# A change to a kernel

A Trainium2 kernel in raw Bass. Each change is traced through the code before it is run; then its result is given, and at the end why.

## The inputs

From the reference program:

~~~python
D_MODEL = 1024
BATCH = 1
SEQ = 512
DEPTH = 2
GRID_W = 64
CTX_LEN = 256
N_EVEN = (DEPTH + 1) // 2
N_ODD = DEPTH // 2
EPS = 1e-6
ML_HEADS = 4
ML_DK = 64
ML_DV = 128
ML_CHUNK = 64
SC_WIDTH = D_MODEL // 2
CONV_K = 3
HYB_SIZES = (ML_HEADS * ML_DK, ML_HEADS * ML_DK, ML_HEADS * ML_DV, ML_HEADS * ML_DV, 4 * ML_HEADS, SC_WIDTH, SC_WIDTH, SC_WIDTH)
HYB_IN = sum(HYB_SIZES)
HYB_OUT = ML_HEADS * ML_DV + SC_WIDTH
ATT_HEADS = 16
KV_HEADS = 4
HEAD_DIM = 64
ATT_IN = (ATT_HEADS + 2 * KV_HEADS) * HEAD_DIM
Q_BLOCK = 128
ROPE_THETA = 10000.0
MLP_HIDDEN = 4 * D_MODEL
MEM_LEN = 256
ROPE_THETA_2 = 500000.0
MLA_HEADS = 8
MLA_NOPE = 64
MLA_ROPE = 32
MLA_V = 64
MLA_Q_LORA = 384
MLA_KV_LORA = 256
DIFF_HEADS = 8
DIFF_D = 64
DIFF_ROT = DIFF_D // 4
MEM_HEADS = 4
MEM_HD = 128
N_BRANCH = 3
D_FF = 4 * D_MODEL
DEEPNORM_ALPHA = (2 * DEPTH) ** 0.25
DEEPNORM_BETA = (8 * DEPTH) ** -0.25
LN_EPS = 1e-5
MLA_OUT = MLA_HEADS * MLA_V
DIFF_QK = DIFF_HEADS * 2 * DIFF_D
def setup_inputs(seed=0):
    out = dict(first_inputs(seed))
    for name, value in second_inputs(seed + 1).items():
        if name != "x":
            out[name + "_2"] = value
    return out
def setup_inputs(seed=0):
    import zlib
    import numpy as np
    out = dict(_drawn_inputs(seed))
    spreads = {}
    factors = {'mlstm_norm_g': 5.931,
     'q_norm_g': 8.0,
     'k_norm_g': 8.0,
     'b_gate_2': 8.0,
     'mla_q_norm_2': 8.0,
     'mla_kv_norm_2': 8.0,
     'mla_w_uq_2': 3.527,
     'diff_lambda_2': 5.394,
     'diff_subln_2': 8.0}
    for name, (base, spread) in spreads.items():
        noise = np.random.default_rng([zlib.crc32(name.encode()), seed]).standard_normal(out[name].shape)
        drawn = base * np.exp(spread * noise) if base else spread * noise
        out[name] = __import__('jax').numpy.asarray(drawn.astype(out[name].dtype))
    for name, factor in factors.items():
        out[name] = (out[name] * factor).astype(out[name].dtype)
    return out
~~~

## The kernel

This version passes the check below. Parts that the changes do not touch are left out, as marked.

~~~python
from contextlib import ExitStack, contextmanager
import concourse.bass as bass
from concourse import mybir
F32, F32R, I32 = mybir.dt.float32, mybir.dt.float32r, mybir.dt.int32
ACT, ALU, AXX, AXXY = mybir.ActivationFunctionType, mybir.AluOpType, mybir.AxisListType.X, mybir.AxisListType.XY
P = 128
D, KT = 1024, 8
CTX, SEQ = 256, 512
TOK = CTX + SEQ
HALF = TOK // 2
X0 = CTX
EPS, LN_EPS = 1e-6, 1e-5
# ... lines 13 to 20 left out
QUARTERS = 4
# ... lines 22 to 26 left out
class Count:
    def __init__(self, credit=0):
        self.base, self.k = credit, 0
    def next(self, n=1):
        self.k += n
        return self.base + self.k
# ... lines 33 to 37 left out
        self.scored, self.exps_done, self.maxima_ready, self.combined = Count(), Count(), Count(), Count()
        self.high_done, self.low_ready, self.raw_done, self.turned_ready = Count(), Count(), Count(), Count()
        self.operands_ready, self.values_ready = Count(), Count()
        self.output_done, self.roots_done, self.diag_ready, self.scaled = Count(), Count(), Count(), Count()
class Tiles:
    def __init__(self, done, entered, free=None):
        self.done, self.entered, self.free = done, entered, free
# ... lines 45 to 49 left out
    def take(self, pe):
        b, uses = self.reserve()
        pe.wait_ge(self.free[b], uses)
        return b
    def look(self, eng):
        b = self.at % 4
        self.at += 1
        eng.wait_ge(self.done, self.count.next())
        return b
    def skip(self, n=1):
        self.at += n
        self.count.next(n)
@contextmanager
def repeat(eng, trips, tiles, n_tiles, counts=(), chain=None):
# ... lines 64 to 72 left out
    tiles.at = 0
# ... lines 74 to 85 left out
    tiles.at = 0
    for (c, s), (b, k) in zip(pairs, starts):
        c.base, c.k = b, k + trips * s
def build(nc, a, out, n_blocks, extra):
    with ExitStack() as ctx:
        def sb(name, shape, dt=F32):
            return ctx.enter_context(nc.sbuf_tensor(name, shape, dt))
        def sem(name):
            return ctx.enter_context(nc.semaphore(name))
        psum = ctx.enter_context(nc.psum_tensor("psum", [P, 8, 512], F32))
        X = sb("X", [P, KT, TOK])
        Hh, Hl = sb("Hh", [P, KT, TOK], F32R), sb("Hl", [P, KT, TOK], F32R)
        Gh, Gl = sb("Gh", [P, KT, TOK], F32R), sb("Gl", [P, KT, TOK], F32R)
        raw = sb("raw", [P, 2, WORDS])
        Wh, Wl = sb("Wh", [P, 2, WORDS], F32R), sb("Wl", [P, 2, WORDS], F32R)
        M = sb("M", [P, 4096])
# ... lines 102 to 107 left out
        S0, S1 = sb("S0", [P, 512]), sb("S1", [P, 512])
        tab = sb("tab", [P, 4 * SEQ])
        const = sb("const", [P, CONST_COLS])
        ident, ones, bones, rot0, rot1, rot2 = (const[:, i * P:(i + 1) * P] for i in range(6))
# ... lines 112 to 121 left out
        soft = sb("soft", [P, 12])
# ... lines 123 to 126 left out
        w_landed = [sem("w_landed0"), sem("w_landed1")]
        w_high, w_low = sem("w_high"), sem("w_low")
        tile_done = sem("tile_done")
        bank_free = [sem(f"bank_free{b}") for b in range(4)]
        acc_done, acc_free = sem("acc_done"), sem("acc_free")
        handed, hand_free = sem("handed"), sem("hand_free")
        v_chain, a_chain = sem("v_chain"), sem("a_chain")
        for_pe, for_act = sem("for_pe"), sem("for_act")
        consts_loaded = sem("consts_loaded")
        loaded, layer_loaded, stored = sem("loaded"), sem("layer_loaded"), sem("stored")
        masks_loaded = sem("masks_loaded")
        ada_landed = [sem(f"ada_landed{s}") for s in range(4)]
        stage_landed = [sem(f"stage_landed{s}") for s in range(ADA_SLOTS)]
        ada_used, ada_summed = sem("ada_used"), sem("ada_summed")
        x_final, loops_entered = sem("x_final"), sem("loops_entered")
        layer_used, rows_done, sines = sem("layer_used"), sem("rows_done"), sem("sines")
        scored, exps_done, maxima_ready, combined = sem("scored"), sem("exps_done"), sem("maxima_ready"), sem("combined")
        high_done, low_ready, raw_done, turned_ready = sem("high_done"), sem("low_ready"), sem("raw_done"), sem("turned_ready")
# ... lines 145 to 150 stand in the diff
        head_values_high, head_values_ready = sem("head_values_high"), sem("head_values_ready")
        head_high, head_summed = sem("head_high"), sem("head_summed")
        block = ctx.enter_context(nc.Block())
        ada_read = []
        started_at = {"first": [], "latent": []}
        names = dict(locals())
        pe_program(nc, block, names, n_blocks)
        @block.sync
        def _(sp):
            sp.dma_start(vec[:], a["vec"]).then_inc(consts_loaded, 16)
            sp.dma_start(const[:], a["const"]).then_inc(consts_loaded, 16)
            for n in range(ADA_FIRST):
                if n == 4:
                    for dst, src in ((X[:, :, 0:CTX], a["ctxT"].rearrange("(k p) t -> p k t", p=P)),
                                     (X[:, :, X0:TOK], a["xT"].rearrange("(k p) t -> p k t", p=P))):
# ... lines 166 to 190 left out
            for k in range(KT):
                sp.wait_ge(x_final, 3 * KT + k + 1)
                sp.dma_start(out[k * P:(k + 1) * P, :], X[:, k, X0:TOK]).then_inc(stored, 16)
# ... lines 194 to 197 left out
def pool_program(nc, block, v, n_blocks):
    raw, Wh, Wl, stage, soft = (v[n] for n in ("raw", "Wh", "Wl", "stage", "soft"))
    @block.gpsimd
    def _(pool):
        converted, shares = [0], Count()
# ... lines 203 to 207 left out
        def low_blocks(until):
            while converted[0] < until:
                n = converted[0]
                if n % 2 == 0 and until - n >= 4:
                    with pool.Fori(n // 2, until // 2) as i:
                        for s in range(2):
                            low_block(2 * i + s, s)
                    converted[0] = until // 2 * 2
                else:
# ... lines 217 to 229 stand in the diff
            s, j = n % 16 % 3, n % 2
            for c in range(2):
                e = stage[:, s, c * SEQ:(c + 1) * SEQ]
                pool.tensor_scalar(e, e, soft[:, 4 * j + 2 + c:4 * j + 3 + c], None, ALU.mult).then_inc(v["combined"], 1)
        low_blocks(n_blocks)
VEC, LVEC = {}, {}
# ... lines 236 to 247 left out
        lo, hi = max(t0, p0), min(t0 + n, p0 + pn)
# ... lines 249 to 260 left out
def hybrid_scratch(v):
    M = v["M"]
    return [M[:, i * TOK:(i + 1) * TOK] for i in (1, 2, 3)] + [M[:, 3328:4096]]
def gate_rows(v, d):
    M = v["M"]
# ... lines 266 to 272 left out
def latent_scratch(v):
    M = v["M"]
    kv, kv_sq, q_sq = ([M[:, t * SEQ:(t + 1) * SEQ] for t in ts] for ts in ((0, 1), (2, 3), (4, 5, 6)))
    return kv, kv_sq, q_sq, M[:, 7 * SEQ:8 * SEQ], v["sc"][:, 48:52], v["sc"][:, 52:56]
def layer_norm_scratch(v):
    M, sc = v["M"], v["sc"]
    scaled = [M[:, i * SEQ:(i + 1) * SEQ] for i in range(KT)]
# ... lines 280 to 282 left out
def norm_scratch(v, at):
    M = v["M"]
# ... lines 285 to 293 left out
def act_program(nc, block, v, n_blocks, extra):
    X, M, hand, raw, Wh, psum, vec, lvec, sc, tab = (v[n] for n in ("X", "M", "hand", "raw", "Wh", "psum", "vec", "lvec", "sc", "tab"))
    S0, S1, D32 = v["S0"], v["S1"], v["D32"]
    handed, hand_free, a_chain, for_act = v["handed"], v["hand_free"], v["a_chain"], v["for_act"]
    @block.scalar
    def _(act):
        tiles = Tiles(v["tile_done"], v["loops_entered"])
# ... lines 301 to 303 left out
        def next_weights():
# ... lines 305 to 307 left out
            act.activation(Wh[:, s], raw[:, s], ACT.Copy).then_inc(v["w_high"], 1)
# ... lines 309 to 328 left out
        def head_begun():
            nonlocal point
            for j, (t0, n) in enumerate(ALL_SEGS):
                b = tiles.look(act)
                act.activation(v["Gh"][0:64, 7, t0:t0 + n], psum[0:64, b, 0:n], ACT.Copy, scale=0.125).then_inc(v["head_high"], 1)
                act.activation(v["Kh"][0:64, t0:t0 + n], psum[64:128, b, 0:n], ACT.Copy).then_inc(v["head_high"], 1)
# ... lines 335 to 369 left out
        def shifted_layer_norm(bcol, residual, followed=True):
# ... lines 371 to 374 left out
            for k in range(KT):
                act.wait_ge(for_act, wants.next())
                bias = v["lvec"][:, bcol + k:bcol + k + 1]
# ... lines 378 to 388 left out
        def shifted_rms(segs, layer, which, at=1024):
# ... lines 390 to 397 left out
            scaled = norm_scratch(v, at)
# ... lines 399 to 454 left out
        for tt in range(6):
# ... lines 456 to 479 left out
        for h in range(ML_HEADS):
# ... lines 481 to 486 left out
            for group, n in ((0, CTX), (1, SEQ)):
                tiles.skip(2)
                for step, (kt, dirs) in enumerate(ML_KEYS[group]):
                    act.wait_ge(for_act, wants.next())
                    for d in dirs:
                        lo, hi, dg = ml_range(group, kt, d)
                        S, j = (S0, 0) if d == "f" else (S1, 1)
                        bias = dict(bias=v["acol"][:, j, kt, h:h + 1])
# ... lines 495 to 528 left out
        diff_counts = DiffCounts()
# ... lines 530 to 546 left out
        act.sem_inc(v["exps_done"], 2)
# ... lines 548 to 552 left out
def second_act(act, v, tiles, used, used_centred, give, from_bank, loop, l, mlp, shifted_layer_norm, wants,
               next_weights, diff_counts):
    lvec, sc, psum = v["lvec"], v["sc"], v["psum"]
    def gate_from(b, i, m):
        at = LVEC["b_gate"] + i * KT + m
        from_bank(b, SEQ, ACT.Sigmoid, bias=lvec[:, at:at + 1])
    def gate(i, m):
        gate_from(used(), i, m)
    def high_sums(ms):
        act.wait_ge(v["for_act"], wants.next())
        for m in ms:
            act.activation(v["Gh"][:, m, X0:TOK], v["M"][:, m * SEQ:(m + 1) * SEQ], ACT.Copy).then_inc(v["high_done"], 1)
# ... lines 565 to 576 left out
    kv, kv_sq, q_sq, _, _, _ = latent_scratch(v)
    act.wait_ge(v["layer_loaded"], 64 + 16 * l)
    def latent_queries(t):
# ... lines 580 to 582 left out
        act.activation(q_sq[t], psum[:, b, :], ACT.Square).then_inc(v["handed"], 1)
# ... lines 584 to 590 left out
    from_bank(tiles.look(act), 4, ACT.Sqrt, scale=1.0 / 256, bias=sc[:, 60:61])
# ... lines 592 to 600 left out
    diff_act(act, v, tiles, next_weights, gate_from, diff_counts)
    branch(1, False, True)
    memory_act(act, v, tiles, next_weights, gate, diff_counts)
# ... lines 604 to 611 left out
def attention_views(v):
    flat = v["stage"].rearrange("p s c -> p (s c)")
    exps = [flat[:, 1536 * s:1536 * (s + 1)] for s in range(2)]
    k32, k2 = v["tab"][:, 0:TOK], v["tab"][:, TOK:2 * TOK]
    M = v["M"]
    q_raw, q_sq = ([M[:, (t + j) * SEQ:(t + j + 1) * SEQ] for j in range(2)] for t in (2, 4))
# ... lines 618 to 624 stand in the diff
def attention_act(act, v, tiles, next_weights, counts):
# ... lines 626 to 649 stand in the diff
            c = slice(j * HALF, (j + 1) * HALF)
            act.activation(k32[:, c], psum[:, b, 0:HALF], ACT.Copy)
            act.activation(k2[:, c], psum[:, b, 0:HALF], ACT.Square).then_inc(v["raw_done"], 1)
        next_weights()
    def queries(t):
        b = tiles.look(act)
        act.activation(q_raw[t], psum[:, b, :], ACT.Copy, scale=vec[:, VEC["qg"]:VEC["qg"] + 1])
        act.activation(q_sq[t], psum[:, b, :], ACT.Square).then_inc(v["raw_done"], 1)
        next_weights()
    def values():
        for j in range(2):
            b = tiles.look(act)
            act.activation(v_raw[:, j * HALF:(j + 1) * HALF], psum[:, b, 0:HALF], ACT.Copy).then_inc(v["raw_done"], 1)
        next_weights()
    def root(n):
        b = tiles.look(act)
        act.activation(roots[:, 0:n], psum[:, b, 0:n], ACT.Sqrt, scale=1.0 / 64, bias=v["sc"][:, 60:61]).then_inc(v["roots_done"], 1)
    def high_keys():
        act.activation(Kh[:], k32, ACT.Copy).then_inc(v["high_done"], 1)
    def high_queries(t):
        act.activation(Qh[:], q_raw[t], ACT.Copy).then_inc(v["high_done"], 1)
    def high_values():
        for c, n in ((0, 4), (4, 2)):
            b = tiles.look(act)
            act.activation(Vh[:, c:c + n, :], psum[:, b, 0:n * P].rearrange("p (k d) -> p k d", d=P), ACT.Copy).then_inc(v["high_done"], 1)
# ... lines 675 to 726 left out
def latent_act(act, v, tiles, from_bank, next_weights, gate_from, gate, counts):
    psum, X, stage, soft, S0 = (v[n] for n in ("psum", "X", "stage", "soft", "S0"))
    root_q = latent_scratch(v)[4]
    Hh, Gh, Kh, Qh, Vh = (v[n] for n in ("Hh", "Gh", "Kh", "Qh", "Vh"))
    def exps(n):
# ... lines 732 to 736 left out
        last.then_inc(v["exps_done"], 1)
    def raw_queries():
        b = tiles.look(act)
        act.activation(S0[0:96, :], psum[0:96, b, :], ACT.Copy, scale=96 ** -0.5).then_inc(v["raw_done"], 1)
    def keys_and_raw_values(head):
        b = tiles.look(act)
        r = 4 + 2 * (head % 2)
        act.activation(Kh[0:64, 0:SEQ], psum[0:64, b, :], ACT.Copy).then_inc(v["high_done"], 1)
        act.activation(X[:, r:r + 2, 0:CTX], psum[:, b, :].rearrange("p (a t) -> p a t", t=CTX), ACT.Copy).then_inc(v["raw_done"], 1)
    def high_queries():
        act.wait_ge(v["turned_ready"], counts.turned_ready.next())
        act.activation(Qh[0:96, :], S0[0:96, :], ACT.Copy).then_inc(v["high_done"], 1)
    def high_values():
        b = tiles.look(act)
        act.activation(Vh[:, 0:4, :], psum[:, b, :].rearrange("p (a d) -> p a d", d=P), ACT.Copy).then_inc(v["high_done"], 1)
    def high_weights(qt):
        b = tiles.look(act)
        act.activation(Hh[:, qt // 2:KT:2, qt % 2 * P:(qt % 2 + 1) * P], psum[:, b, :].rearrange("p (a q) -> p a q", q=P),
                       ACT.Copy).then_inc(v["high_done"], 1)
    def high_output(head):
        b = tiles.look(act)
        rows = slice(64 * (head % 2), 64 * (head % 2) + 64)
        act.activation(Gh[rows, head // 2, X0:TOK], psum[64:128, b, :], ACT.Copy).then_inc(v["high_done"], 1)
# ... lines 760 to 764 left out
    def high_twin(c):
        act.wait_ge(v["turned_ready"], counts.turned_ready.next())
        act.activation((Qh[:], Kh[:, 0:SEQ])[c].rearrange("p (a t) -> p a t", t=CTX), X[:, 2 * c:2 * c + 2, 0:CTX],
                       ACT.Copy).then_inc(v["high_done"], 1)
    take_twin(0, 64 ** -0.5)
    raw_queries()
    from_bank(tiles.look(act), 4, ACT.Sqrt, scale=1.0 / 384, bias=v["sc"][:, 60:61])
# ... lines 772 to 777 left out
        more, before = h < 7, h > 0
# ... lines 779 to 803 left out
def diff_act(act, v, tiles, next_weights, gate_from, counts):
    psum, X, stage, soft, S0, S1 = (v[n] for n in ("psum", "X", "stage", "soft", "S0", "S1"))
    Hh, Gh, Kh, Qh, Vh = (v[n] for n in ("Hh", "Gh", "Kh", "Qh", "Vh"))
    def halves(x):
        return x.rearrange("p (a t) -> p a t", t=CTX)
    def exps(n):
        s, j = n % 3, n % 2
        act.wait_ge(v["maxima_ready"], counts.maxima_ready.next())
        for c in range(2):
            last = act.activation(stage[:, s, c * SEQ:(c + 1) * SEQ], psum[:, 4 + 2 * j + c, :], ACT.Exp,
                                  bias=soft[:, 4 * j + c:4 * j + c + 1], accum_out=soft[:, 4 * j + 2 + c:4 * j + 3 + c])
# ... lines 815 to 835 left out
    def output():
        b = tiles.look(act)
        act.activation(S0[:], psum[:, b, :], ACT.Copy)
        act.activation(S1[:], psum[:, b, :], ACT.Square).then_inc(v["output_done"], 1)
# ... lines 840 to 846 left out
        more, before = h < 7, h > 0
# ... lines 848 to 890 left out
def memory_act(act, v, tiles, next_weights, gate, counts):
    psum, X, stage, soft, sc = (v[n] for n in ("psum", "X", "stage", "soft", "sc"))
    Hh, Gh, Kh, Qh, Vh = (v[n] for n in ("Hh", "Gh", "Kh", "Qh", "Vh"))
    def exps(h):
        for i in range(2):
            act.wait_ge(v["maxima_ready"], counts.maxima_ready.next())
            for a in range(2):
                c, q = 4 * (h % 2) + 2 * i + a, 2 * i + a
                last = act.activation(stage[:, h % 3, q * CTX:(q + 1) * CTX], psum[:, 4 + 2 * (h % 2) + i, a * CTX:(a + 1) * CTX], ACT.Exp,
                                      bias=soft[:, c:c + 1], accum_out=sc[:, 20 + c:21 + c])
        last.then_inc(v["exps_done"], 1)
    def high(dst, src):
        act.activation(dst, src, ACT.Copy).then_inc(v["high_done"], 1)
# ... lines 904 to 941 left out
def pe_program(nc, block, v, n_blocks):
    Hh, Hl, Gh, Gl, Wh, Wl = (v[n] for n in ("Hh", "Hl", "Gh", "Gl", "Wh", "Wl"))
    Ph, Pl, Qh, Ql, Kh, Kl, Vh, Vl = (v[n] for n in ("Ph", "Pl", "Qh", "Ql", "Kh", "Kl", "Vh", "Vl"))
    psum, S0, S1, M, tab, diag, onesr = (v[n] for n in ("psum", "S0", "S1", "M", "tab", "diag", "onesr"))
    ones, bones, ident, rot0, rot1, rot2 = (v[n] for n in ("ones", "bones", "ident", "rot0", "rot1", "rot2"))
    @block.tensor
    def _(pe):
        tiles = Tiles(v["tile_done"], v["loops_entered"], v["bank_free"])
        n_block, low, ready, acc = [0], Count(2 * QUARTERS), Count(), Count()
        repeated = [0]
        def blocks_started():
            return n_block[0] + repeated[0]
# ... lines 954 to 983 left out
            mm.then_inc(v["tile_done"], 1)
        def project_block(act, segs, per_k=None, ks=range(KT)):
# ... lines 986 to 988 left out
        def project_first(*segs_of):
# ... lines 990 to 1000 left out
                            mm.then_inc(v["tile_done"], 1)
        def exact(dst_rows, n, lhsT, rhs):
            b = tiles.take(pe)
            pe.matmul(psum[0:dst_rows, b, 0:n], lhsT, rhs, start=True, stop=True).then_inc(v["tile_done"], 1)
# ... lines 1005 to 1022 left out
                column_sums(tiles.take(pe), 0, S0).then_inc(v["tile_done"], 1)
# ... lines 1024 to 1034 left out
            column_sums(b, 12, last_squares(v)).then_inc(v["tile_done"], 1)
# ... lines 1036 to 1050 left out
            mm.then_inc(v["tile_done"], 1)
# ... lines 1052 to 1065 left out
                        mm.then_inc(v["tile_done"], 1)
        def back(segs, beside=None):
# ... lines 1068 to 1090 left out
        def ada_products(q):
            b = tiles.take(pe)
            for j in range(2):
# ... lines 1094 to 1103 left out
                for k in range(KT):
                    rows = slice(32 * (k % 4), 32 * (k % 4) + 32)
# ... lines 1106 to 1110 left out
                    mm.then_inc(v["tile_done"], 1)
# ... lines 1112 to 1118 left out
            mm.then_inc(v["tile_done"], 1)
# ... lines 1120 to 1142 left out
                    mm.then_inc(v["tile_done"], 1)
# ... lines 1144 to 1168 left out
        for h in range(ML_HEADS):
# ... lines 1170 to 1184 left out
                        head_spread(tiles.take(pe), j, v["tile_done"])
# ... lines 1186 to 1189 left out
                head_sums(tiles.take(pe), v["tile_done"])
# ... lines 1191 to 1197 left out
            for group, g0, n in ((0, 0, CTX), (1, X0, SEQ)):
# ... lines 1199 to 1203 left out
                def values(kt, d, count):
# ... lines 1205 to 1211 left out
                    c, first, last = slice(lo, hi), d not in started, count
# ... lines 1213 to 1223 left out
                            True, True).then_inc(v["tile_done"], 1)
# ... lines 1225 to 1241 left out
                mm.then_inc(v["tile_done"], 1)
# ... lines 1243 to 1254 left out
        for part in parts:
            output_part((3,), *part)
        ada(point)
        for m in range(2, KT):
            project_block(G, ALL_SEGS)
        rms_stats(ALL_SEGS)
# ... lines 1261 to 1267 stand in the diff
        rms_stats(X_SEGS)
        mlp(X_SEGS)
        for l in range(2):
            _, kv_sq, q_sq, kv_diag, _, _ = latent_scratch(v)
            def square_sums(squares):
                wait_ready()
                column_sums(tiles.take(pe), 0, squares).then_inc(v["tile_done"], 1)
            if l == 0:
                project_first(X_SEGS)
                project_block(H, X_SEGS)
            else:
                project_first(X_SEGS, X_SEGS)
            project_block(H, X_SEGS)
            square_sums(kv_sq[0])
            project_block(H, X_SEGS)
            wait_ready()
            exact(96, SEQ, rot1[0:96, 0:96], S0[0:96, :])
# ... lines 1285 to 1288 left out
            exact(P, 2, ones[0:64, :], v["sc"][0:64, 16:18])
            project_block(H, X_SEGS)
            project_block(H, X_SEGS)
            wait_ready()
            cq = [tuple(g[:, 4 + t, X0:TOK] for g in G) for t in range(3)]
            latent_pe(pe, v, tiles, weights, project_block, mm3, exact, cq, n_block, lambda: square_sums(q_sq[0]), diff_counts, blocks_started)
            tools = tiles, weights, project, project_block, wait_ready, mm3, psum, v["tile_done"]
            branch(pe, tools, H, G, True, lambda: None)
            last_spread = diff_pe(pe, v, tiles, weights, project_block, mm3, exact, diff_counts)
            branch(pe, tools, H, G, False, last_spread)
            memory_pe(pe, v, tiles, project_block, mm3, diff_counts)
            branch(pe, tools, H, G, True, lambda: None)
            for m in range(KT):
                project_block(G, X_SEGS, per_k=1 if m == 0 else 0, ks=OUT_ORDER)
                centre(m)
# ... lines 1304 to 1318 stand in the diff
            pe.wait_ge(v["operands_ready"], counts.operands_ready.next())
        for c in range(2):
            k = slice(c * HALF, (c + 1) * HALF)
            for i, (x, y) in enumerate(((Qh, Kh), (Qh, Kl), (Ql, Kh))):
                for a in range(2):
                    rows = slice(64 * a, 64 * a + 64)
                    mm = pe.matmul(psum[:, 4 + 2 * a + c, 0:HALF], x[rows, q], y[rows, k], start=i == 0, stop=i == 2)
                    if i == 2:
                        mm.then_inc(v["scored"], 1)
# ... lines 1328 to 1342 stand in the diff
        dst = psum[:, b, :].rearrange("p (a q) -> p a q", a=2)
        for kt in range(6):
            w = [g[:, 2 * kt:2 * kt + 2, 0:CTX] if kt < 4 else p[:, kt - 4, :].rearrange("p (a q) -> p a q", a=2)
                 for g, p in zip(G, (Ph, Pl))]
            mm = mm3(dst, (Vh[:, kt, :], Vl[:, kt, :]), w, kt == 0, kt == 5)
        mm.then_inc(v["tile_done"], 1)
    def keys():
        project_block(H, ALL_SEGS)
    def queries():
        project_block(H, X_SEGS)
# ... lines 1353 to 1363 left out
        mm.then_inc(v["tile_done"], 1)
# ... lines 1365 to 1369 left out
    def rotated_keys():
        pe.wait_ge(v["keys_scaled"], keys_scaled.next())
# ... lines 1372 to 1374 left out
    def turned_values():
        pe.wait_ge(v["raw_done"], counts.raw_done.next(2))
        for c, n in ((0, 4), (4, 2)):
            b = tiles.take(pe)
            for i in range(n):
                mm = pe.transpose(psum[:, b, i * P:(i + 1) * P], v_raw[:, (c + i) * P:(c + i + 1) * P], ident)
            mm.then_inc(v["tile_done"], 1)
    project_first(ALL_SEGS, X_SEGS)
# ... lines 1383 to 1388 left out
    square_sums(1)
    turned_values()
    for g in range(4):
        more = g < 3
        for u in range(8):
# ... lines 1394 to 1402 stand in the diff
                rotated_queries(1)
                if more:
                    keys()
            if u == 1 and g == 2:
                turned_values()
            if more:
# ... lines 1409 to 1414 left out
                    queries()
                if u == 5:
                    rotated_keys()
                if u == 6:
                    rotated_queries(0)
# ... lines 1420 to 1428 stand in the diff
    Ph, Pl, Wh, Wl = (v[n] for n in ("Ph", "Pl", "Wh", "Wl"))
    def scores(n):
        j = n % 2
        v["started_at"]["latent"].append(blocks_started())
        pe.wait_ge(v["exps_done"], counts.exps_done.next())
        for c in range(2):
            q = slice((2 * j + c) * P, (2 * j + c + 1) * P)
            mm3(psum[:, 4 + 2 * j + c, :], (Qh[0:96, q], Ql[0:96, q]), (Kh[0:96, 0:SEQ], Kl[0:96, 0:SEQ]),
                True, True).then_inc(v["scored"], 1)
    def queries():
# ... lines 1439 to 1442 left out
        for k in range(3):
            mm = mm3(psum[0:96, b, :], (uq[0][:, k], uq[1][:, k]), cq[k], k == 0, k == 2)
        mm.then_inc(v["tile_done"], 1)
# ... lines 1446 to 1454 left out
        mm.then_inc(v["tile_done"], 1)
    def turned_values(head):
        b = tiles.take(pe)
        for tt in range(4):
            mm = pe.transpose(psum[:, b, tt * P:(tt + 1) * P], X[:, 4 + 2 * (head % 2) + tt // 2, tt % 2 * P:(tt % 2 + 1) * P], ident)
        mm.then_inc(v["tile_done"], 1)
    def turned_weights(n):
        for c in range(2):
            b = tiles.take(pe)
            pe.wait_ge(v["combined"], counts.combined.next())
# ... lines 1465 to 1467 left out
            mm.then_inc(v["tile_done"], 1)
    def output():
        b = tiles.take(pe)
        pe.wait_ge(v["values_ready"], counts.values_ready.next())
        pe.wait_ge(v["low_ready"], counts.low_ready.next())
        dst = psum[:, b, :].rearrange("p (a t) -> p a t", a=2)
        for kt in range(4):
            mm = mm3(dst, (Vh[:, kt, :], Vl[:, kt, :]), tuple(x[:, 2 * kt:2 * kt + 2, 0:CTX] for x in (Hh, Hl)), kt == 0, kt == 3)
        mm.then_inc(v["tile_done"], 1)
# ... lines 1477 to 1486 left out
        more, before = h < 7, h > 0
# ... lines 1488 to 1511 left out
def diff_pe(pe, v, tiles, weights, project_block, mm3, exact, counts):
    psum, X, stage, S1, diag = (v[n] for n in ("psum", "X", "stage", "S1", "diag"))
    Hh, Hl, Qh, Ql, Kh, Kl, Vh, Vl = (v[n] for n in ("Hh", "Hl", "Qh", "Ql", "Kh", "Kl", "Vh", "Vl"))
    ones, ident, rot2 = v["ones"], v["ident"], v["rot2"]
    def scores(n):
        j, q = n % 2, slice(n % 4 * P, (n % 4 + 1) * P)
        pe.wait_ge(v["exps_done"], counts.exps_done.next())
        for i, (x, y) in enumerate(((Qh, Kh), (Qh, Kl), (Ql, Kh))):
            for c in range(2):
                rows = slice(64 * c, 64 * c + 64)
# ... lines 1522 to 1524 left out
    def turned_weights(n, b=None):
        b = tiles.take(pe) if b is None else b
        pe.wait_ge(v["combined"], counts.combined.next())
        for kt in range(4):
            mm = pe.transpose(psum[:, b, kt * P:(kt + 1) * P], stage[:, n % 3, kt * P:(kt + 1) * P], ident)
        mm.then_inc(v["tile_done"], 1)
# ... lines 1531 to 1536 left out
        for tt in range(4):
            mm = pe.transpose(psum[:, b, tt * P:(tt + 1) * P], X[:, 6 + tt // 2, tt % 2 * P:(tt % 2 + 1) * P], ident)
        mm.then_inc(v["tile_done"], 1)
    def output():
        b = tiles.take(pe)
        pe.wait_ge(v["values_ready"], counts.values_ready.next())
        pe.wait_ge(v["low_ready"], counts.low_ready.next())
        dst = psum[:, b, :].rearrange("p (a t) -> p a t", a=2)
        for kt in range(4):
            mm = mm3(dst, (Vh[:, kt, :], Vl[:, kt, :]), tuple(x[:, 2 * kt:2 * kt + 2, 0:CTX] for x in (Hh, Hl)), kt == 0, kt == 3)
        mm.then_inc(v["tile_done"], 1)
# ... lines 1548 to 1552 left out
        mm.then_inc(v["tile_done"], 1)
# ... lines 1554 to 1567 left out
        mm.then_inc(v["tile_done"], 1)
# ... lines 1569 to 1573 left out
        for tt in range(2):
            mm = pe.transpose(psum[:, b, tt * P:(tt + 1) * P], X[:, 6, tt * P:(tt + 1) * P], ident)
        mm.then_inc(v["tile_done"], 1)
# ... lines 1577 to 1580 left out
            pe.matmul(psum[:, b, :], ones, diag[:].rearrange("p b q -> p (b q)"), start=True, stop=True).then_inc(v["tile_done"], 1)
        return issue
    for h in range(8):
        more, before = h < 7, h > 0
# ... lines 1585 to 1613 left out
def memory_pe(pe, v, tiles, project_block, mm3, counts):
    psum, X, stage, ident = (v[n] for n in ("psum", "X", "stage", "ident"))
# ... lines 1616 to 1633 left out
            mm.then_inc(v["tile_done"], 1)
    def output(h):
        b = tiles.take(pe)
        pe.wait_ge(v["values_ready"], counts.values_ready.next())
        pe.wait_ge(v["low_ready"], counts.low_ready.next())
        dst = psum[:, b, :].rearrange("p (a t) -> p a t", a=2)
        for kt in range(2):
            at = 4 * (h % 2) + 2 * kt
            mm = mm3(dst, (Vh[:, kt, :], Vl[:, kt, :]), tuple(x[:, at:at + 2, 0:CTX] for x in H), kt == 0, kt == 1)
        mm.then_inc(v["tile_done"], 1)
# ... lines 1644 to 1646 left out
        for tt in range(2):
            mm = pe.transpose(psum[:, b, tt * P:(tt + 1) * P], X[:, 6, tt * P:(tt + 1) * P], ident)
        mm.then_inc(v["tile_done"], 1)
# ... lines 1650 to 1666 left out
def branch(pe, tools, H, G, paired, between=None):
    tiles, weights, project, project_block, wait_ready, mm3, psum, tile_done = tools
    for m in range(0, KT, 2):
# ... lines 1670 to 1675 left out
        if begun:
# ... lines 1677 to 1679 left out
            def half(w, j):
# ... lines 1681 to 1702 left out
def dve_program(nc, block, v, a, out):
    X, M, tab, hand, psum, S0, S1 = (v[n] for n in ("X", "M", "tab", "hand", "psum", "S0", "S1"))
    Hh, Hl, Gh, Gl, Kh, Kl, Qh, Ql, Vh, Vl, Ph, Pl = (v[n] for n in ("Hh", "Hl", "Gh", "Gl", "Kh", "Kl", "Qh", "Ql", "Vh", "Vl", "Ph", "Pl"))
    vec, lvec, mod, sc, ident, ones, diag, acol = (v[n] for n in ("vec", "lvec", "mod", "sc", "ident", "ones", "diag", "acol"))
# ... lines 1707 to 1709 left out
    def _(dve):
        tiles = Tiles(v["tile_done"], v["loops_entered"])
# ... lines 1712 to 1714 left out
        def do(ins):
            ins.then_inc(chain_sem, 1)
            dve.wait_ge(chain_sem, chain.next())
        def tt(dst, x, y, op):
            do(dve.tensor_tensor(dst, x, y, op))
# ... lines 1720 to 1731 left out
        def take(n, p=slice(0, P)):
            dve.wait_ge(v["handed"], took.next())
            s = slot[0] % 2
            slot[0] += 1
            return hand[p, s, 0:n]
        def give_back():
            dve.sem_inc(v["hand_free"], 1)
        def look():
            b = tiles.look(dve)
            return b
        def free(b):
            dve.sem_inc(v["bank_free"][b], 1)
        def tt_last(b, dst, x, y, op):
            dve.tensor_tensor(dst, x, y, op).then_inc(v["bank_free"][b], 1)
# ... lines 1746 to 1768 left out
        def rms(segs, layer, which, at=1024):
# ... lines 1770 to 1785 left out
            for k in range(KT + 1):
                if k < KT:
                    for lo, hi, c in parts:
                        if k == 0:
                            dve.wait_ge(v["spread_done"], spread.next())
                        last = dve.scalar_tensor_tensor(out=T[k % 3][:, lo:hi], in0=X[:, k, lo:hi], scalar=A[:, 8 * c + k:8 * c + k + 1],
                                                        in1=psum[:, 5 - c, 0:hi - lo], op0=ALU.mult, op1=ALU.mult)
                    last.then_inc(v["for_act"], 1)
                if k > 0:
                    dve.wait_ge(v["handed"], took.next())
                    for lo, hi, c in parts:
                        last = dve.scalar_tensor_tensor(out=Hl[:, k - 1, lo:hi], in0=T[(k - 1) % 3][:, lo:hi],
# ... lines 1798 to 1838 left out
        def layer_norm(gcol, bcol, residual, followed=True):
# ... lines 1840 to 1857 left out
            for k in range(KT + followed):
# ... lines 1859 to 1867 left out
                if k > 0 and followed:
                    dve.wait_ge(v["handed"], took.next())
                    last = dve.scalar_tensor_tensor(out=Hl[:, k - 1, X0:TOK], in0=T[(k - 1) % 4], scalar=lvec[:, bcol + k - 1:bcol + k],
# ... lines 1871 to 1876 left out
        def add_gated(m, segs, part, followed=False):
            for t0, n in segs:
                b = look()
                if part is None:
                    last = dve.scalar_tensor_tensor(out=X[:, m, t0:t0 + n], in0=X[:, m, t0:t0 + n], scalar=1.0, in1=psum[:, b, 0:n],
                                                    op0=ALU.mult, op1=ALU.add)
                else:
                    for lo, hi, c in parts_of(t0, n):
                        last = dve.scalar_tensor_tensor(out=X[:, m, lo:hi], in0=psum[:, b, lo - t0:hi - t0], scalar=mod[:, part, m, c:c + 1],
# ... lines 1886 to 2178 left out
        diff_counts = DiffCounts()
# ... lines 2180 to 2232 left out
        for l in range(2):
            dve.wait_ge(v["layer_loaded"], 64 + 16 * l)
            kv, kv_sq, q_sq, kv_diag, root_q, root_kv = latent_scratch(v)
# ... lines 2236 to 2266 left out
            dve.tensor_tensor(kv_diag.rearrange("p (b q) -> p b q", q=P), ident.unsqueeze(1).broadcast_to([P, 4, P]),
                              root_kv.unsqueeze(2).broadcast_to([P, 4, P]), ALU.mult).then_inc(v["for_pe"], 1)
# ... lines 2269 to 2298 left out
            def low_sums(ms):
                for m in ms:
                    dve.wait_ge(v["high_done"], diff_counts.high_done.next())
# ... lines 2302 to 2335 left out
            for m in range(KT):
                b = look()
                stt(X[:, m, X0:TOK], X[:, m, X0:TOK], ALPHA, psum[:, b, :], ALU.mult, ALU.add)
# ... lines 2339 to 2344 left out
                centred_sums(m)
            layer_norm(LVEC["ln2_g"], LVEC["ln2_b"], False, followed=l == 0)
            dve.sem_inc(v["layer_used"], 1)
def attention_dve(dve, v, look, free, do, tt, tt_last, ts, stt, counts):
    psum, vec, S0, ident, M = (v[n] for n in ("psum", "vec", "S0", "ident", "M"))
# ... lines 2350 to 2355 stand in the diff
        for a in range(2):
            dve.wait_ge(v["scored"], counts.scored.next(3 if a == 0 else 1))
            do(dve.tensor_reduce(neg[:, a:a + 1], psum[:, 4 + 2 * a:6 + 2 * a, 0:HALF], AXXY, ALU.max, negate=True))
            dve.tensor_tensor(bias[:, a:a + 1], neg[:, a:a + 1], root_q[g % 2][t][:, 2 * qt + a:2 * qt + a + 1],
# ... lines 2360 to 2366 stand in the diff
        for i in range(3):
            b = look()
            high()
            low, bank = key_rows(Gl, Pl, i, u % 4), psum[:, b, :].rearrange("p (k q) -> p k q", q=P)
            if i < 2:
                tt_last(b, low, bank, key_rows(Gh, Ph, i, u % 4).bitcast(F32), ALU.subtract)
            else:
# ... lines 2374 to 2391 stand in the diff
            dve.wait_ge(v["raw_done"], counts.raw_done.next())
            free(b)
    def inverse_roots(g, t):
        b = look()
        dve.wait_ge(v["roots_done"], counts.roots_done.next())
        free(b)
        n = 14 if t == 0 else 8
        do(dve.reciprocal(roots[:, 0:n], roots[:, 0:n]))
        ts(root_q[g % 2][t], roots[:, n - 8:n], 64 ** -0.5, ALU.mult)
        if t == 0:
            dve.tensor_tensor(diag, ident.unsqueeze(1).broadcast_to([P, 6, P]), roots[:, 0:6].unsqueeze(2).broadcast_to([P, 6, P]),
                              ALU.mult).then_inc(v["diag_ready"], 1)
    def scale_keys():
        for j in range(2):
            b = look()
            k = k32[:, j * HALF:(j + 1) * HALF]
            stt(k, k, vec[:, VEC["kg"]:VEC["kg"] + 1], psum[:, b, 0:HALF], ALU.mult, ALU.mult)
            free(b)
        dve.sem_inc(v["keys_scaled"], 1)
# ... lines 2411 to 2418 left out
    def low_queries(t):
        high()
        dve.tensor_tensor(Ql[:], q_raw[t], Qh[:].bitcast(F32), ALU.subtract).then_inc(v["operands_ready"], 1)
# ... lines 2422 to 2441 left out
    for g in range(4):
        more = g < 3
        for u in range(8):
# ... lines 2445 to 2447 left out
            combine(u)
            if u == 3:
                low_queries(1)
            if u == 7 and more:
                low_keys()
# ... lines 2453 to 2460 stand in the diff
                turn(q_raw[1])
                if more:
                    raw_taken(2)
            if u == 1 and g == 2:
                low_values()
            if more:
# ... lines 2467 to 2473 left out
                if u == 5:
                    turn(k32[:, X0:TOK])
                if u == 6:
                    turn(q_raw[0])
                    inverse_roots(g + 1, 1)
# ... lines 2479 to 2484 stand in the diff
    Hh, Hl, Gh, Gl, Kh, Kl, Qh, Ql, Vh, Vl = (v[n] for n in ("Hh", "Hl", "Gh", "Gl", "Kh", "Kl", "Qh", "Ql", "Vh", "Vl"))
    X = v["X"]
    sinM, cosM, sinD, cosD = tables
    def maxima(n):
        j = n % 2
        dve.wait_ge(v["scored"], counts.scored.next(2))
        largest = soft[:, 4 * j:4 * j + 2]
        do(dve.tensor_reduce(largest, psum[:, 4 + 2 * j:6 + 2 * j, :], AXX, ALU.max, negate=True))
        dve.tensor_tensor(largest, largest, root_q[:, 2 * j:2 * j + 2], ALU.mult).then_inc(v["maxima_ready"], 1)
    def divide(n):
        s, j = n % 3, n % 2
        dve.wait_ge(v["exps_done"], counts.exps_done.next())
        over = soft[:, 4 * j + 2:4 * j + 4]
        dve.reciprocal(over, over).then_inc(v["shares_ready"], 1)
    def high():
        dve.wait_ge(v["high_done"], counts.high_done.next())
# ... lines 2501 to 2515 left out
    def low_keys(first=False):
# ... lines 2517 to 2543 left out
    def low_output(head):
        b = look()
        high()
        rows = slice(64 * (head % 2), 64 * (head % 2) + 64)
# ... lines 2548 to 2563 left out
        hi, lo = (x.rearrange("p (a t) -> p a t", t=CTX) for x in ((Qh[:], Ql[:]), (Kh[:, 0:SEQ], Kl[:, 0:SEQ]))[c])
# ... lines 2565 to 2580 left out
        more, before = h < 7, h > 0
# ... lines 2582 to 2610 left out
def diff_dve(dve, v, look, free, do, tt, tt_last, ts, stt, tables, neg_lam, gain, gate, for_pe, counts):
    psum, X, stage, soft, S0, ident = (v[n] for n in ("psum", "X", "stage", "soft", "S0", "ident"))
    Hh, Hl, Gh, Gl, Kh, Kl, Qh, Ql, Vh, Vl = (v[n] for n in ("Hh", "Hl", "Gh", "Gl", "Kh", "Kl", "Qh", "Ql", "Vh", "Vl"))
# ... lines 2614 to 2623 left out
    def combine(n):
# ... lines 2625 to 2629 left out
        first, second = stage[:, s, 0:SEQ], stage[:, s, SEQ:2 * SEQ]
# ... lines 2631 to 2633 left out
    def high():
        dve.wait_ge(v["high_done"], counts.high_done.next())
# ... lines 2636 to 2656 left out
        hi, lo = ((Qh[:], Ql[:]), (Kh[:, 0:SEQ], Kl[:, 0:SEQ]))[c]
# ... lines 2658 to 2678 left out
        dve.sem_inc(v["scaled"], 1)
# ... lines 2680 to 2684 left out
    for h in range(8):
        more, before = h < 7, h > 0
# ... lines 2687 to 2726 left out
        else:
            low_memory()
            operands_complete()
            first = gate()
# ... lines 2731 to 2743 left out
def memory_dve(dve, v, look, free, do, tt, ts, stt, gate, for_pe, counts):
    psum, stage, soft, sc = (v[n] for n in ("psum", "stage", "soft", "sc"))
    Hh, Hl, Gh, Gl, Kh, Kl, Qh, Ql, Vh, Vl = (v[n] for n in ("Hh", "Hl", "Gh", "Gl", "Kh", "Kl", "Qh", "Ql", "Vh", "Vl"))
# ... lines 2747 to 2758 left out
            dve.tensor_scalar(e, e, over[:, q:q + 1], None, ALU.mult).then_inc(v["combined"], 1)
    def low(dst, src, hi):
# ... lines 2761 to 2818 left out
    def block(m, cols, rows=slice(None), width=P):
# ... lines 2820 to 2880 left out
        first = branch(0, slice(0, 512), True)
# ... lines 2882 to 2979 left out
~~~

## The check

Each version is built for the chip and then run in the instruction-level simulator with its race detector on. The run must end, and the outputs must be finite and agree with the reference within bounds. A version can fail by a data race, a semaphore race, a deadlock, NaN or inf, wrong values, a read of memory that it has not written, or a refusal by the build. The simulator fills memory that was never written with NaN and refuses most reads of bytes that still belong to an earlier tile.

## Change 1, to the kernel above

~~~diff
--- before.py
+++ after.py
@@ -145,6 +145,8 @@
         operands_ready, values_ready = sem("operands_ready"), sem("values_ready")
         output_done, roots_done, diag_ready, scaled = sem("output_done"), sem("roots_done"), sem("diag_ready"), sem("scaled")
         keys_scaled = sem("keys_scaled")
+        sums_inverted, sums_spread, sums_copied = sem("sums_inverted"), sem("sums_spread"), sem("sums_copied")
+        outputs_scaled = sem("outputs_scaled")
         shares_ready = sem("shares_ready")
         spread_done, squared = sem("spread_done"), sem("squared")
         value_block_done, head_values_done = sem("value_block_done"), sem("head_values_done")
@@ -217,13 +219,6 @@
                     low_block(n, n % 2)
                     converted[0] += 1
         pool.sem_inc(v["w_low"], 2 * QUARTERS)
-        exp, total = attention_views(v)[0], attention_views(v)[8]
-        for u, started in enumerate(v["started_at"]["first"]):
-            low_blocks(started + 2)
-            pool.wait_ge(v["shares_ready"], shares.next())
-            for a in range(2):
-                e = exp[u % 2][:, TOK * a:TOK * (a + 1)]
-                pool.tensor_scalar(e, e, total[u % 2][:, a:a + 1], None, ALU.mult).then_inc(v["combined"], 1)
         for n, started in enumerate(v["started_at"]["latent"]):
             low_blocks(started + 2)
             pool.wait_ge(v["shares_ready"], shares.next())
@@ -618,7 +613,7 @@
     v_raw = M[:, 6 * SEQ:6 * SEQ + TOK]
     soft = v["ada_sum"][:, 0, :]
     root_q = [[soft[:, 20 + 16 * p + 8 * t:28 + 16 * p + 8 * t] for t in range(2)] for p in range(2)]
-    return exps, k32, k2, q_raw, q_sq, v_raw, soft[:, 12:14], soft[:, 14:16], (soft[:, 16:18], soft[:, 66:68]), soft[:, 52:66], root_q
+    return exps, k32, k2, q_raw, q_sq, v_raw, soft[:, 12:14], soft[:, 14:16], [soft[:, 68 + 2 * s:70 + 2 * s] for s in range(4)], soft[:, 52:66], root_q
 def key_rows(wide, narrow, i, qt):
     q = slice(qt % 2 * P, (qt % 2 + 1) * P)
     return wide[:, 4 * i:4 * i + 4, q] if i < 2 else narrow[:].rearrange("p k (a q) -> p (k a) q", a=2)[:, :, q]
@@ -626,24 +621,26 @@
     psum, vec = v["psum"], v["vec"]
     Gh, Ph, Kh, Qh, Vh = (v[n] for n in ("Gh", "Ph", "Kh", "Qh", "Vh"))
     exp, k32, k2, q_raw, q_sq, v_raw, neg, bias, total, roots, root_q = attention_views(v)
+    scaled = Count()
     def exps(g, u):
         t, qt = u // 4, u % 4
         for a in range(2):
             act.wait_ge(v["maxima_ready"], counts.maxima_ready.next())
             e = exp[u % 2][:, TOK * a:TOK * (a + 1)].rearrange("p (c k) -> p c k", c=2)
             act.activation(e, psum[:, 4 + 2 * a:6 + 2 * a, 0:HALF], ACT.Exp, scale=root_q[g % 2][t][:, 2 * qt + a:2 * qt + a + 1],
-                           bias=bias[:, a:a + 1], accum_out=total[u % 2][:, a:a + 1]).then_inc(v["exps_done"], 1)
+                           bias=bias[:, a:a + 1], accum_out=total[u % 4][:, a:a + 1]).then_inc(v["exps_done"], 1)
     def high_weights(u):
         for i in range(3):
             b = tiles.look(act)
             act.activation(key_rows(Gh, Ph, i, u % 4), psum[:, b, :].rearrange("p (k q) -> p k q", q=P),
                            ACT.Copy).then_inc(v["high_done"], 1)
     def high_output(g, t, half):
-        b = tiles.look(act)
-        mine, q = slice(64 * (g % 2), 64 * (g % 2) + 64), slice(X0 + 256 * half, X0 + 256 * half + 256)
-        for a in range(2):
-            act.activation(Gh[64 * a:64 * a + 64, 2 * g + t, q], psum[mine, b, 256 * a:256 * a + 256],
-                           ACT.Copy).then_inc(v["high_done"], 1)
+        tiles.skip()
+        act.wait_ge(v["sums_spread"], scaled.next())
+        act.activation(v["S1"][:, 256:512].rearrange("p (j q) -> p j q", q=P), psum[:, 4:6, HALF:SEQ],
+                       ACT.Copy).then_inc(v["sums_copied"], 1)
+        act.wait_ge(v["outputs_scaled"], scaled.k)
+        act.activation(Gh[:, 2 * g + t, X0 + 256 * half:X0 + 256 * half + 256], v["S1"][:, 0:256], ACT.Copy).then_inc(v["high_done"], 1)
     def keys():
         for j in range(2):
             b = tiles.look(act)
@@ -1261,7 +1258,7 @@
         mlp(ALL_SEGS)
         rms_stats(ALL_SEGS)
         diff_counts = DiffCounts()
-        attention_pe(pe, v, tiles, project_block, project_first, mm3, exact, diff_counts, blocks_started)
+        attention_pe(pe, v, tiles, project_block, project_first, mm3, exact, diff_counts)
         wait_ready()
         for m in range(KT):
             project_block(G, X_SEGS)
@@ -1304,15 +1301,15 @@
             layer_stats()
             mlp(X_SEGS, centre)
             layer_stats()
-def attention_pe(pe, v, tiles, project_block, project_first, mm3, exact, counts, blocks_started):
+def attention_pe(pe, v, tiles, project_block, project_first, mm3, exact, counts):
     psum, hand, ident, ones, bones, rot0 = (v[n] for n in ("psum", "hand", "ident", "ones", "bones", "rot0"))
     H, G, Ph, Pl = (v["Hh"], v["Hl"]), (v["Gh"], v["Gl"]), v["Ph"], v["Pl"]
     Qh, Ql, Kh, Kl, Vh, Vl = (v[n] for n in ("Qh", "Ql", "Kh", "Kl", "Vh", "Vl"))
     exp, k32, k2, q_raw, q_sq, v_raw = attention_views(v)[:6]
-    keys_scaled = Count()
+    total = attention_views(v)[8]
+    keys_scaled, inverted, scaled = Count(), Count(), Count()
     def scores(g, u):
         q = slice(u % 4 * P, (u % 4 + 1) * P)
-        v["started_at"]["first"].append(blocks_started())
         if g or u:
             pe.wait_ge(v["exps_done"], counts.exps_done.next(2))
         if u % 4 == 0:
@@ -1328,15 +1325,23 @@
     def turned_weights(u):
         for i in range(3):
             b = tiles.take(pe)
-            if i == 0:
-                pe.wait_ge(v["combined"], counts.combined.next(2))
             for k in range(2):
                 for a in range(2):
                     at = TOK * a + (2 * i + k) * P
                     mm = pe.transpose(psum[:, b, (2 * k + a) * P:(2 * k + a + 1) * P], exp[u % 2][:, at:at + P], ident)
             mm.then_inc(v["tile_done"], 1)
-    def output(first_of_values):
+    def spread_sums(pair):
+        pe.wait_ge(v["sums_inverted"], inverted.next(2))
+        if scaled.k:
+            pe.wait_ge(v["outputs_scaled"], scaled.k)
+        scaled.next()
+        for j in range(2):
+            mm = pe.matmul(psum[:, 4 + j, HALF:SEQ], total[2 * (pair % 2) + j].unsqueeze(2).broadcast_to([P, 2, 64]), ident,
+                           start=True, stop=True)
+        mm.then_inc(v["sums_spread"], 1)
+    def output(pair, first_of_values):
         b = tiles.take(pe)
+        spread_sums(pair)
         pe.wait_ge(v["low_ready"], counts.low_ready.next(2))
         if first_of_values:
             pe.wait_ge(v["values_ready"], counts.values_ready.next())
@@ -1394,9 +1399,9 @@
             scores(g, u)
             if u % 2:
                 if u > 1:
-                    output(u == 3 and g % 2 == 0)
+                    output((u - 3) // 2, u == 3 and g % 2 == 0)
                 elif g > 0:
-                    output(False)
+                    output(3, False)
             if g or u:
                 turned_weights(u - 1)
             if u == 0:
@@ -1420,9 +1425,9 @@
                     square_sums(1)
                     if g == 1:
                         keys()
-    counts.exps_done.next(2)
+    pe.wait_ge(v["exps_done"], counts.exps_done.next(2))
     turned_weights(7)
-    output(False)
+    output(3, False)
 def latent_pe(pe, v, tiles, weights, project_block, mm3, exact, cq, n_block, query_sums, counts, blocks_started):
     psum, X, stage, S0, ident, rot1 = (v[n] for n in ("psum", "X", "stage", "S0", "ident", "rot1"))
     Hh, Hl, Qh, Ql, Kh, Kl, Vh, Vl = (v[n] for n in ("Hh", "Hl", "Qh", "Ql", "Kh", "Kl", "Vh", "Vl"))
@@ -2350,6 +2355,7 @@
     Gh, Gl, Ph, Pl, Kh, Kl, Qh, Ql, Vh, Vl = (v[n] for n in ("Gh", "Gl", "Ph", "Pl", "Kh", "Kl", "Qh", "Ql", "Vh", "Vl"))
     exp, k32, k2, q_raw, q_sq, v_raw, neg, bias, total, roots, root_q = attention_views(v)
     cosA, sinA = M[:, 0:SEQ], M[:, SEQ:2 * SEQ]
+    scaled = Count()
     diag = v["hand"][:].rearrange("p s c -> p (s c)")[:, 0:TOK].rearrange("p (b q) -> p b q", q=P)
     def maxima(g, u):
         t, qt = u // 4, u % 4
@@ -2360,7 +2366,7 @@
                               ALU.mult).then_inc(v["maxima_ready"], 1)
     def combine(u):
         dve.wait_ge(v["exps_done"], counts.exps_done.next(2))
-        dve.reciprocal(total[u % 2], total[u % 2]).then_inc(v["shares_ready"], 1)
+        dve.reciprocal(total[u % 4], total[u % 4]).then_inc(v["sums_inverted"], 1)
     def high(n=1):
         dve.wait_ge(v["high_done"], counts.high_done.next(n))
     def low_weights(u):
@@ -2374,18 +2380,20 @@
                 tt(low, bank, key_rows(Gh, Ph, i, u % 4).bitcast(F32), ALU.subtract)
         free(b)
         dve.sem_inc(v["low_ready"], 1)
+    def scaled_output(g):
+        b = look()
+        mine = slice(64 * (g % 2), 64 * (g % 2) + 64)
+        dve.wait_ge(v["sums_copied"], scaled.next())
+        for a in range(2):
+            rows = slice(64 * a, 64 * a + 64)
+            out = dve.tensor_tensor(v["S1"][rows, 0:256], psum[mine, b, 256 * a:256 * a + 256], v["S1"][rows, 256:512], ALU.mult)
+        out.then_inc(v["outputs_scaled"], 1)
+        dve.wait_ge(v["outputs_scaled"], scaled.k)
+        free(b)
     def low_output(g, t, half):
-        b = look()
-        mine, q = slice(64 * (g % 2), 64 * (g % 2) + 64), slice(X0 + 256 * half, X0 + 256 * half + 256)
-        high(2)
-        rows = slice(0, 64), slice(64, P)
-        dve.tensor_tensor(Gl[rows[0], 2 * g + t, q], psum[mine, b, 0:256], Gh[rows[0], 2 * g + t, q].bitcast(F32), ALU.subtract)
-        low, bank, hi = Gl[rows[1], 2 * g + t, q], psum[mine, b, 256:512], Gh[rows[1], 2 * g + t, q].bitcast(F32)
-        if (g, t, half) == (3, 1, 1):
-            tt(low, bank, hi, ALU.subtract)
-            free(b)
-        else:
-            tt_last(b, low, bank, hi, ALU.subtract)
+        q = slice(X0 + 256 * half, X0 + 256 * half + 256)
+        high()
+        do(dve.tensor_tensor(Gl[:, 2 * g + t, q], v["S1"][:, 0:256], Gh[:, 2 * g + t, q].bitcast(F32), ALU.subtract))
     def raw_taken(n=1):
         for _ in range(n):
             b = look()
@@ -2453,8 +2461,10 @@
                 low_queries(0)
             if u % 2:
                 if u > 1:
+                    scaled_output(g)
                     low_output(g, (u - 3) // 4, (u - 3) // 2 % 2)
                 elif g > 0:
+                    scaled_output(g - 1)
                     low_output(g - 1, 1, 1)
                 low_weights(u - 1)
             if u == 0:
@@ -2479,6 +2489,7 @@
                     if g == 1:
                         raw_taken(2)
     low_weights(7)
+    scaled_output(3)
     low_output(3, 1, 1)
 def latent_dve(dve, v, look, free, do, tt, tt_last, ts, tables, root_q, query_roots, gate, for_pe, counts):
     psum, stage, soft, S0, S1 = (v[n] for n in ("psum", "stage", "soft", "S0", "S1"))
~~~

### Trace

1. Hunks in order.
- Semaphores: four new ones, `sums_inverted`, `sums_spread`, `sums_copied`, `outputs_scaled`.
- Pool: the first attention's multiplications of `exp` by `total` go, with their `shares_ready` waits and `combined` increments.
- Views: `total` becomes four slots, `soft[:, 68:76]`, inside `ada_sum`.
- ACT: `exps` accumulates into `total[u % 4]`. `high_output` copies `psum[:, 4:6, HALF:SEQ]` to `S1[:, 256:512]`, then later `S1[:, 0:256]` to `Gh`.
- Calls: `blocks_started` is dropped from `attention_pe`.
- PE: `turned_weights` drops the `combined` wait. `spread_sums` writes columns 384:512 of banks 4 and 5. `output` takes a pair, and the tail waits on `exps_done`.
- DVE: `combine` increments `sums_inverted`. `scaled_output` multiplies bank b by S1 into S1. `low_output` subtracts from S1.

2. Counts left behind by the Pool removal. Does the latent part still match? Pool's `shares` starts at 0, the first attention's `combine` no longer raises `shares_ready`, and PE no longer advances `counts.combined`. Both sides lose the same amounts. `low_blocks(started + 2)` now runs through the earlier blocks without stopping for shares, so it can only convert earlier. The call and definition of `attention_pe` agree. Balanced.

3. `exp` buffers. `turned_weights(u - 1)` follows `scores(g, u)`, which waits `exps_done.next(2)` for u-1. At the tail the former silent count is now a real wait, before `turned_weights(7)`. Reuse: exps(u+1) overwrites the buffer of u-1, and depends on scores(u+1), issued on PE after those transposes. The Trainium skill's TensorE page says matmuls complete in program order, so the buffer is safe.

4. `total` slots. Pair 0 is u=0,1, slots 0,1, spread at u=3. Exps(4) rewrites slot 0 and needs scores(4), which follow that spread on PE. Pair 1 is slots 2,3, spread at u=5, rewritten by exps(6) of the same g. Pair 3 is u=6,7, slots 2,3, spread at u=1 of the next g, before exps(2). `sums_inverted` reaches 2, 4, 6, 8 per group, matching `inverted.next(2)`. The first write of each slot is ACT's `accum_out`, awaited by `combine`. The width of `ada_sum` stands on a left-out line; whether column 75 exists is not shown.

5. Algebra and operands. The stationary operand `[P, 2, 64]` has 128 columns, the moving one is `ident`, fp32. Output row m, column q gets the inverse of query q for a = m // 64. Output columns in bank 4+j are for query tile j. After the ACT copy, S1[64a.., 256 + 128j + q] matches `psum[mine, b, 256*a + 128*j + q]`. Rows 64*(g%2) going to rows 64*a is the shift that the removed code also made. The product reads one PSUM and one SBUF tensor; `low_output` reads two SBUF tensors, both from partition 0. Values agree with normalising after the product.

6. S1 hazards. Trip 1: the copy writes 256:512, DVE writes 0:256, ACT waits `outputs_scaled` 1 and reads 0:256, and DVE waits `high()` before its subtraction. Trip 2's copy needs spread 2, which waits `outputs_scaled` 1. DVE's second write to 0:256 follows `high()` and the `do` of trip 1. `outputs_scaled` is raised only by the a=1 instruction, and a=0 stands ahead of it in the strict FIFO. No overlap of bytes is found.

7. Deadlock. At u=3 PE waits for inversions 0,1, done by DVE in earlier trips; ACT waits for the spread; DVE waits for tile b and the copy; ACT waits for DVE's product. At u=5 PE needs product 1, which needed only PE work from u=3. `low_ready` for pair 0 comes at DVE's u=1 and, by the pattern, u=2. The tail has the same shape. `tiles.skip()` advances ACT by exactly the one tile that `output` takes. `high_done` goes from two to one per output on both sides. The chain advances.

8. Banks 4 and 5. Who else uses them when PE spreads? Take g=0, u=3. PE issues scores(3): banks 4..7, columns 0:384, raising `scored` to 4 for this trip. Then `output(0, True)` takes a bank and runs `pe.matmul(psum[:, 4 + j, HALF:SEQ], ...)`. Its waits are `sums_inverted` ≥ 2, met by `combine(1)`, and nothing at all for `outputs_scaled`, as `scaled.k` is 0.
DVE's maxima(3) meanwhile waits `scored.next(3)` and runs `tensor_reduce` over `psum[:, 4:6, 0:HALF]`. `combine(1)` belongs to an earlier trip than maxima(3), so that wait does not put the reduction before the spread. `combine(3)` does need exps(3), but PE does not wait for it here. Columns differ, 384:512 against 0:384; banks and all four quadrants are the same.

9. Do different columns excuse it? The PSUM page states that a TensorE write and a VectorE read of one bank and quadrant at once is `PSUM_COLLISION`, disjoint columns included. Without an order between the two, only a different bank or quadrant helps. The scores loop itself keeps to that: a=0 is reduced in banks 4,5 after the third increment, while the remaining write goes to bank 7. The spread breaks the separation, whatever time the reduction takes.

10. The same spread against ACT: exps(3), a=0, reads banks 4,5 once its maximum is ready, also unordered with the spread. And after the copy: scores(4) waits for exps(3), whereas ACT's `psum[:, 4:6, HALF:SEQ]` copy is not counted by `exps_done`. If the copy stands after exps(3) in ACT's stream and no later wait of PE covers it (those loop lines are left out), PE can write bank 4 while ACT reads it. At u=5 the wait for `outputs_scaled` 1 concerns the previous pair and does not order maxima(5).

11. Accumulation bits. The spread's `start=True` clears the bits of banks 4,5, but each score group has already ended in PE order and the next begins with `start=i == 0`. No partial sum is lost.

12. Weighing. Bytes, counts, slots and algebra hold on the printed lines; the width of `ada_sum` is the unseen risk. The first fault met is at g=0, u=3: PE's spread into banks 4 and 5 with no order against DVE's maximum, or ACT's exponential, over the same banks. The forecast is a reported PSUM bank conflict; the doubt is whether the detector looks at banks or only at bytes.

Verdict before the run: it fails with a data race (chance of passing: 36 in 100).

### Result

The version was refused by the build.

~~~text
AssertionError: matmul: the stationary operand (lhsT) lowers to [[512, 128], [1, 2], [0, 64]], which must be a [K, M] pattern with exactly one free dimension (got 3 dims including the partition dim); slice or rearrange lhsT so its free dims merge (the compiler back end: "RHS AP can only have one free dimension")
  line 1261, in _: attention_pe(pe, v, tiles, project_block, project_first, mm3, exact, diff_counts)
  line 1402, in attention_pe: output((u - 3) // 2, u == 3 and g % 2 == 0)
  line 1344, in output: spread_sums(pair)
  line 1339, in spread_sums: mm = pe.matmul(psum[:, 4 + j, HALF:SEQ], total[2 * (pair % 2) + j].unsqueeze(2).broadcast_to([P, 2, 64]), ident,
~~~

## Trying a fix

The build refuses the first `spread_sums` call, at g=0, u=3. The stationary operand is `total[2 * (pair % 2) + j].unsqueeze(2).broadcast_to([P, 2, 64])`. It lowers to a partition dim `[512, 128]`, then `[1, 2]` over the two inverses, then `[0, 64]` for the repeats. Steps 1 and 0 cannot merge into one run of 128 columns, and `lhsT` may have only one free dimension. Step 5 counted the 128 columns but not the dimensions. The change introduced this matmul. One repair is to feed each inverse as its own one-dimensional repeat and still put it on output rows 64a to 64a+63. Two matmuls per query tile, one for each a, do that without a new buffer or semaphore. Exchanging the operands would transpose the result. No other printed stationary operand is a two-dimensional broadcast.

~~~diff
--- before.py
+++ after.py
@@ -1337,6 +1337,7 @@
         scaled.next()
         for j in range(2):
-            mm = pe.matmul(psum[:, 4 + j, HALF:SEQ], total[2 * (pair % 2) + j].unsqueeze(2).broadcast_to([P, 2, 64]), ident,
-                           start=True, stop=True)
+            for a in range(2):
+                mm = pe.matmul(psum[64 * a:64 * a + 64, 4 + j, HALF:SEQ],
+                               total[2 * (pair % 2) + j][:, a:a + 1].broadcast_to([P, 64]), ident, start=True, stop=True)
         mm.then_inc(v["sums_spread"], 1)
     def output(pair, first_of_values):
~~~

Each `lhsT` is now 128 partitions by one dimension of 64 repeats with step 0, so the refusal should go. The halves occupy separate quadrants, so neither `start=True` clears the other's bits. The last matmul still raises `sums_spread` once, after the other three. The risks are a refusal of the zero step and the fault of steps 8 to 10, untouched here: the spread shares banks 4 and 5 with `maxima`, `exps` and the next scores. A byte-wise detector would accept that. Chance of passing: 56 in 100.

The patched version failed with a data race.

~~~text
PsumBankConflict: PSUM bank conflict (core 0): DVE READ(psum) and the earlier PE WRITE(psum) both use PSUM bank 4, partitions 0-31, and nothing orders them: the earlier instruction is PE instruction #6354 and engine DVE is only synchronized with PE instructions through #6352. Two engines may not access one 2048-byte PSUM bank within the same 32-partition quadrant at the same time, reads included and whether or not their bytes overlap (here partitions 0-63 on PE and 0-127 on DVE): the bank is one single-ported RAM per partition and the hardware does not arbitrate. On trn2 the NEFF runs to completion and NRT reports TRAINIUM_NC_ERROR_TYPE_PSUM_COLLISION (NRT_EXEC_COMPLETED_WITH_ERR, code 1004), a colliding read can return corrupted data and a colliding Activation or DVE write is mostly dropped; measured for every pairing of a PE write, an Activation read or write and a DVE read or write in one block, clean across quadrants and across banks. Order the two with a semaphore wait, or put them on different banks. (neuron-cc's scheduler fences such pairs, in a pass concourse does not run; Ti
~~~

### A second try, on top of the first

The refusal is gone; the fault that steps 8 to 10 found now shows. DVE's read of bank 4 is unordered with PE #6354, whose partitions 0-63 are the a=0 half of the spread. DVE is synchronized through #6352. That fits `maxima(g, u)`, likely on a left-out loop line, after its wait for three `scored` increments: the fourth score is #6353 and the spread follows. One repair is a wait for `exps_done` for trip u before the in-loop spread, since those exponentials follow both reductions; the tail has this wait already. The wait reads the count without advancing it, because the next `scores` counts the same two increments. Step 10 names the mirror slip: `scores` may write banks 4 and 5 during the ACT copy. It therefore also waits for `sums_copied` to reach `scaled.k`.

~~~diff
--- before.py
+++ after.py
@@ -1310,4 +1310,6 @@
     keys_scaled, inverted, scaled = Count(), Count(), Count()
     def scores(g, u):
+        if scaled.k:
+            pe.wait_ge(v["sums_copied"], scaled.k)
         q = slice(u % 4 * P, (u % 4 + 1) * P)
         if g or u:
@@ -1400,4 +1402,6 @@
             scores(g, u)
             if u % 2:
+                if g or u > 1:
+                    pe.wait_ge(v["exps_done"], counts.exps_done.base + counts.exps_done.k + 2)
                 if u > 1:
                     output((u - 3) // 2, u == 3 and g % 2 == 0)
~~~

Reductions and exponentials of trip u now precede the spread, and the ACT copy precedes the next scores, so no reader of banks 4 and 5 stays unordered. `exps_done` reaches the awaited count from `scores(u)` alone, because `combine(u)` already precedes `scaled_output` on DVE. A deadlock would need ACT to place `high_output` after the next exponentials. The other risks are an earlier or later user of `S1` or of `ada_sum` on left-out lines. None of these looks likely. Chance of passing: 73 in 100.

The patched version passed the check.

The run confirms that the halved operand builds and that the reported bank conflict is gone; the patched version was not run on a chip. The patch cures the refusal and the reported conflict, with slightly more order than needed: only the a=0 exponentials read banks 4 and 5, so a count of 1 past `exps_done` would do. The `sums_copied` wait was not tested alone, and whether the next `scores` could meet the ACT copy without it rests on left-out lines. Spreading into a tile bank might avoid both waits.

## Why change 1 failed

The operand limit is the builder's, stated in its message. Here the two free dimensions do not merge: the outer step is 1, while the inner step times its count is 0 × 64 = 0. Before the change no printed matmul took `total` as an operand, so the limit did not apply.

The second rule is the one that step 9 takes from the Trainium skill's PSUM page: two engines need an order between them for each bank and quadrant. Before the change, on the printed lines of `attention_pe`, PE wrote the score banks only in `scores`, whose wait on `exps_done` put it behind the previous trip's readers. `spread_sums` wrote there within the same trip, with no such wait.

The trace in hindsight. Step 5 went wrong. It wrote "The stationary operand `[P, 2, 64]` has 128 columns" and checked only the algebra, taking a product of 2 × 64 for one run of 128 columns. It never asked whether the operand is a legal pattern. Writing out the steps, 1 for the pair and 0 for the repeat, shows before any run that they cannot merge.

Steps 8 and 9 hold: once the operand was legal, the detector reported their conflict between the spread and DVE, so it looks at banks and not only at bytes. The conflicts of step 10 were not reported by themselves, and the one with the ACT copy depends on left-out lines; the patched version orders both. Step 12 ranked the bank conflict first, though a refusal by the build precedes any race.

To carry over. When a change feeds a matmul a stationary operand built with `unsqueeze` and `broadcast_to`, write out its [step, count] pairs and check that the free dimensions merge into one, before tracing values or ordering. Then check the order of its output against the other engines by PSUM bank and quadrant, whatever the columns.
